# One-bank PSUM accumulators in eight slots, and a reworked kernel tail: final projection, closing norm and output stores

A Trainium2 kernel in Tile, reviewed for correctness before it was run.

## The reference

~~~python
import jax, jax.numpy as jnp
from jax import lax
import numpy as np
D_MODEL = 2048
BATCH = 1
SEQ = 256
DEPTH = 1
DEC_BATCH = 8
DEC_SEQ = 1
PAST_LEN = 2048
PAGE_SIZE = 128
POOL_WIDTH = D_MODEL // 4
POOL_WINDOWS = (2, 4, 8, 16)
POOL_GROUPS = len(POOL_WINDOWS)
POOL_GROUP_DIM = POOL_WIDTH // POOL_GROUPS
POOL_BUF = max(POOL_WINDOWS) - 1
LRU_WIDTH = D_MODEL // 2
LRU_BLOCKS = 8
LRU_BLOCK_DIM = LRU_WIDTH // LRU_BLOCKS
LRU_CONV = 4
LRU_C = 8.0
CONF_WIDTH = D_MODEL // 4
CONF_CONV = 31
D_FF = 4 * D_MODEL
N_BRANCH = 3
IN_COLS = POOL_WIDTH + 2 * LRU_WIDTH + 2 * CONF_WIDTH
EPS = 1e-6
kernel_name = "hybrid_pool_rglru_conformer_step"
def rms_norm(x, g):
    xf = x.astype(jnp.float32)
    y = xf * lax.rsqrt(jnp.mean(xf * xf, axis=-1, keepdims=True) + EPS)
    return (y * g.astype(jnp.float32)).astype(x.dtype)
def layer_norm(x, g, b):
    xf = x.astype(jnp.float32)
    mu = jnp.mean(xf, axis=-1, keepdims=True)
    var = jnp.mean(jnp.square(xf - mu), axis=-1, keepdims=True)
    y = (xf - mu) * lax.rsqrt(var + EPS)
    return (y * g.astype(jnp.float32) + b.astype(jnp.float32)).astype(x.dtype)
def causal_dwconv(buf, x, w, b):
    ext = jnp.concatenate([buf.astype(x.dtype), x], axis=1)
    out = lax.conv_general_dilated(
        ext, w[:, None, :].astype(x.dtype), window_strides=(1,), padding='VALID',
        dimension_numbers=('NWC', 'WIO', 'NWC'), feature_group_count=x.shape[-1])
    k1 = w.shape[0] - 1
    return out + b.astype(x.dtype), ext[:, ext.shape[1] - k1:]
def pool_mixer(u, buf, start_pos, w_grp, scale):
    B, T, P = u.shape
    ext = jnp.concatenate([buf.astype(u.dtype), u], axis=1)
    cs = jnp.cumsum(ext.astype(jnp.float32), axis=1)
    cs = jnp.concatenate([jnp.zeros((B, 1, P), jnp.float32), cs], axis=1)
    end = cs[:, POOL_BUF + 1:POOL_BUF + 1 + T]
    pos = (start_pos + jnp.arange(T)).astype(jnp.float32)
    pooled = []
    for gi, w in enumerate(POOL_WINDOWS):
        sl = slice(gi * POOL_GROUP_DIM, (gi + 1) * POOL_GROUP_DIM)
        s = end[:, :, sl] - cs[:, POOL_BUF + 1 - w:POOL_BUF + 1 - w + T, sl]
        cnt = jnp.minimum(jnp.float32(w), pos + 1.0)
        pooled.append(s / cnt[None, :, None])
    d = jnp.concatenate(pooled, axis=-1) - u.astype(jnp.float32)
    d = d.astype(u.dtype).reshape(B, T, POOL_GROUPS, POOL_GROUP_DIM)
    y = jnp.einsum('btgc,gcd->btgd', d, w_grp).reshape(B, T, P) * scale
    return y, ext[:, ext.shape[1] - POOL_BUF:]
def rg_lru(x, h0, start_pos, w_a, b_a, w_x, b_x, lam):
    B, T, R = x.shape
    xb = x.reshape(B, T, LRU_BLOCKS, LRU_BLOCK_DIM)
    gate_r = jax.nn.sigmoid((jnp.einsum('btnc,ncd->btnd', xb, w_a).reshape(B, T, R) + b_a).astype(jnp.float32))
    gate_i = jax.nn.sigmoid((jnp.einsum('btnc,ncd->btnd', xb, w_x).reshape(B, T, R) + b_x).astype(jnp.float32))
    log_a = -LRU_C * gate_r * jax.nn.softplus(-lam.astype(jnp.float32))
    reset = ((start_pos + jnp.arange(T)) == 0)[None, :, None]
    a = jnp.where(reset, 0.0, jnp.exp(log_a))
    mult = jnp.where(reset, 1.0, jnp.sqrt(-jnp.expm1(2.0 * log_a)))
    bterm = x.astype(jnp.float32) * gate_i * mult
    bterm = bterm.at[:, 0].add(a[:, 0] * h0.astype(jnp.float32))
    def combine(l, r):
        return (l[0] * r[0], r[0] * l[1] + r[1])
    _, h = lax.associative_scan(combine, (a, bterm), axis=1)
    return h, h[:, -1]
def hybrid_layer(x, pool_buf, lru_buf, lru_h, conf_buf, start_pos, W):
    (g_mix, w_in, w_pool_grp, pool_scale, w_pool_br, w_lru_conv, b_lru_conv,
     w_lru_a, b_lru_a, w_lru_x, b_lru_x, lru_lambda, w_lru_br, w_conf_conv,
     b_conf_conv, g_conf, b_conf, w_conf_br, w_gate, b_gate, w_out, g_mlp,
     w_up, w_down) = W
    xn = rms_norm(x, g_mix)
    z = xn @ w_in
    c0 = POOL_WIDTH
    c1 = c0 + LRU_WIDTH
    c2 = c1 + LRU_WIDTH
    c3 = c2 + CONF_WIDTH
    u_pool, u_lru, u_gel, c_a, c_b = z[..., :c0], z[..., c0:c1], z[..., c1:c2], z[..., c2:c3], z[..., c3:]
    y_pool, new_pool = pool_mixer(u_pool, pool_buf, start_pos, w_pool_grp, pool_scale)
    y_pool = y_pool @ w_pool_br
    xc, new_lru_buf = causal_dwconv(lru_buf, u_lru, w_lru_conv, b_lru_conv)
    h, h_last = rg_lru(xc, lru_h, start_pos, w_lru_a, b_lru_a, w_lru_x, b_lru_x, lru_lambda)
    y_lru = (h.astype(x.dtype) * jax.nn.gelu(u_gel, approximate=True)) @ w_lru_br
    v = c_a * jax.nn.sigmoid(c_b)
    vc, new_conf = causal_dwconv(conf_buf, v, w_conf_conv, b_conf_conv)
    y_conf = jax.nn.silu(layer_norm(vc, g_conf, b_conf)) @ w_conf_br
    gates = jax.nn.sigmoid(xn @ w_gate + b_gate)
    g_a, g_b, g_c = jnp.split(gates, N_BRANCH, axis=-1)
    x = x + (g_a * y_pool + g_b * y_lru + g_c * y_conf) @ w_out
    hid = jnp.square(jax.nn.relu(rms_norm(x, g_mlp) @ w_up))
    x = x + hid @ w_down
    return x, new_pool, new_lru_buf, h_last.astype(x.dtype), new_conf
def setup_inputs(seed: int = 0) -> dict:
    key = jax.random.key(seed)
    ks = jax.random.split(key, 40)
    f32 = jnp.float32
    def nrm(k, shape, scale):
        return jax.random.normal(k, shape, f32) * scale
    D, L = D_MODEL, DEPTH
    p = 1.0 / (1.0 + 0.0)
    a0 = jax.random.uniform(ks[0], (L, LRU_WIDTH), f32, 0.9, 0.999)
    s = a0 ** (1.0 / LRU_C)
    lru_lambda = jnp.log(s) - jnp.log1p(-s)
    return {
        "x_prompt": nrm(ks[1], (BATCH, SEQ, D), 1.0),
        "x_sample": nrm(ks[2], (DEC_BATCH, DEC_SEQ, D), 1.0),
        "state_pool": nrm(ks[3], (L, DEC_BATCH, POOL_BUF, POOL_WIDTH), 1.0),
        "state_lru_conv": nrm(ks[4], (L, DEC_BATCH, LRU_CONV - 1, LRU_WIDTH), 1.0),
        "state_lru_h": nrm(ks[5], (L, DEC_BATCH, LRU_WIDTH), 0.5),
        "state_conf_conv": nrm(ks[6], (L, DEC_BATCH, CONF_CONV - 1, CONF_WIDTH), 1.0),
        "g_mix": 1.0 + nrm(ks[7], (L, D), 0.05),
        "w_in": nrm(ks[8], (L, D, IN_COLS), D ** -0.5),
        "w_pool_grp": nrm(ks[9], (L, POOL_GROUPS, POOL_GROUP_DIM, POOL_GROUP_DIM), POOL_GROUP_DIM ** -0.5),
        "pool_scale": 1.0 + nrm(ks[10], (L, POOL_WIDTH), 0.1),
        "w_pool_br": nrm(ks[11], (L, POOL_WIDTH, D), POOL_WIDTH ** -0.5),
        "w_lru_conv": nrm(ks[12], (L, LRU_CONV, LRU_WIDTH), LRU_CONV ** -0.5),
        "b_lru_conv": nrm(ks[13], (L, LRU_WIDTH), 0.02),
        "w_lru_a": nrm(ks[14], (L, LRU_BLOCKS, LRU_BLOCK_DIM, LRU_BLOCK_DIM), LRU_BLOCK_DIM ** -0.5),
        "b_lru_a": nrm(ks[15], (L, LRU_WIDTH), 0.02),
        "w_lru_x": nrm(ks[16], (L, LRU_BLOCKS, LRU_BLOCK_DIM, LRU_BLOCK_DIM), LRU_BLOCK_DIM ** -0.5),
        "b_lru_x": nrm(ks[17], (L, LRU_WIDTH), 0.02),
        "lru_lambda": lru_lambda,
        "w_lru_br": nrm(ks[18], (L, LRU_WIDTH, D), LRU_WIDTH ** -0.5),
        "w_conf_conv": nrm(ks[19], (L, CONF_CONV, CONF_WIDTH), CONF_CONV ** -0.5),
        "b_conf_conv": nrm(ks[20], (L, CONF_WIDTH), 0.02),
        "g_conf": 1.0 + nrm(ks[21], (L, CONF_WIDTH), 0.05),
        "b_conf": nrm(ks[22], (L, CONF_WIDTH), 0.02),
        "w_conf_br": nrm(ks[23], (L, CONF_WIDTH, D), CONF_WIDTH ** -0.5),
        "w_gate": nrm(ks[24], (L, D, N_BRANCH * D), D ** -0.5),
        "b_gate": nrm(ks[25], (L, N_BRANCH * D), 0.02),
        "w_out": nrm(ks[26], (L, D, D), D ** -0.5),
        "g_mlp": 1.0 + nrm(ks[27], (L, D), 0.05),
        "w_up": nrm(ks[28], (L, D, D_FF), D ** -0.5),
        "w_down": nrm(ks[29], (L, D_FF, D), 0.5 * D_FF ** -0.5),
        "g_final": 1.0 + nrm(ks[30], (D,), 0.05),
    }
def reference(x_prompt, x_sample, state_pool, state_lru_conv, state_lru_h, state_conf_conv,
              g_mix, w_in, w_pool_grp, pool_scale, w_pool_br, w_lru_conv, b_lru_conv,
              w_lru_a, b_lru_a, w_lru_x, b_lru_x, lru_lambda, w_lru_br, w_conf_conv,
              b_conf_conv, g_conf, b_conf, w_conf_br, w_gate, b_gate, w_out, g_mlp,
              w_up, w_down, g_final):
    Bp = x_prompt.shape[0]
    dt = x_prompt.dtype
    xp, xs = x_prompt, x_sample
    pool_p, lconv_p, lh_p, cconv_p = [], [], [], []
    pool_s, lconv_s, lh_s, cconv_s = [], [], [], []
    for l in range(DEPTH):
        W = (g_mix[l], w_in[l], w_pool_grp[l], pool_scale[l], w_pool_br[l], w_lru_conv[l],
             b_lru_conv[l], w_lru_a[l], b_lru_a[l], w_lru_x[l], b_lru_x[l], lru_lambda[l],
             w_lru_br[l], w_conf_conv[l], b_conf_conv[l], g_conf[l], b_conf[l], w_conf_br[l],
             w_gate[l], b_gate[l], w_out[l], g_mlp[l], w_up[l], w_down[l])
        xp, a1, a2, a3, a4 = hybrid_layer(
            xp,
            jnp.zeros((Bp, POOL_BUF, POOL_WIDTH), dt),
            jnp.zeros((Bp, LRU_CONV - 1, LRU_WIDTH), dt),
            jnp.zeros((Bp, LRU_WIDTH), dt),
            jnp.zeros((Bp, CONF_CONV - 1, CONF_WIDTH), dt),
            0, W)
        pool_p.append(a1); lconv_p.append(a2); lh_p.append(a3); cconv_p.append(a4)
        xs, b1, b2, b3, b4 = hybrid_layer(
            xs, state_pool[l], state_lru_conv[l], state_lru_h[l], state_conf_conv[l],
            PAST_LEN, W)
        pool_s.append(b1); lconv_s.append(b2); lh_s.append(b3); cconv_s.append(b4)
    y_prompt = rms_norm(xp, g_final)
    y_sample = rms_norm(xs, g_final)
    return (y_prompt, y_sample,
            jnp.stack(pool_p), jnp.stack(lconv_p), jnp.stack(lh_p), jnp.stack(cconv_p),
            jnp.stack(pool_s), jnp.stack(lconv_s), jnp.stack(lh_s), jnp.stack(cconv_s))
_drawn_inputs = setup_inputs
def setup_inputs(seed=0):
    import zlib
    import numpy as np
    out = dict(_drawn_inputs(seed))
    spreads = {}
    factors = {'b_lru_a': 8.0,
     'b_lru_x': 7.645,
     'b_conf_conv': 4.512,
     'g_conf': 3.502,
     'b_conf': 8.0,
     'b_gate': 8.0,
     'g_mlp': 2.914}
    for name, (base, spread) in spreads.items():
        noise = np.random.default_rng([zlib.crc32(name.encode()), seed]).standard_normal(out[name].shape)
        drawn = base * np.exp(spread * noise) if base else spread * noise
        out[name] = __import__('jax').numpy.asarray(drawn.astype(out[name].dtype))
    for name, factor in factors.items():
        out[name] = (out[name] * factor).astype(out[name].dtype)
    return out
~~~

## The kernel before

This version deadlocked:

~~~text
DeadlockException: Deadlock detected!
Tile acc_600 (needed by I-601, InstMatmult from kernel.py::256) is waiting for a slot of tag 'acc' (without tag= or offset=, a tile's tag is its name) of pool 'psum' (bufs=4); all of that tag's slots are held by acc_423, acc_424, acc_425, acc_426.
If the tiles on a line above must be live at the same time, raise bufs= for their tag or give some of them another tag.
  line 1052, in kernel: with tile.TileContext(nc) as tc:
~~~

Parts that the change does not touch are left out, as marked.

~~~python
from contextlib import ExitStack
import numpy as np
import concourse.bass as bass
import concourse.tile as tile
from concourse import mybir
from concourse._compat import with_exitstack
from concourse.masks import make_identity
F32 = mybir.dt.float32
F32R = mybir.dt.float32r
AF = mybir.ActivationFunctionType
ALU = mybir.AluOpType
AX = mybir.AxisListType
P = 128
D = 2048
TP = 256
TS = 8
N = TP + TS
KD = D // P
EPS = 1e-6
LN_EXP = "natural_log_exp_and_others"
ROOT = "abs_reciprocal_sqrt_and_small"
GELU_C = 1.5957691216057308
GELU_K = 0.044715
_PARAMS = [("pool_scale", 4), ("w_lru_conv", 32), ("b_lru_conv", 8), ("b_lru_a", 8),
           ("b_lru_x", 8), ("lru_lambda", 8), ("w_conf_conv", 124), ("b_conf_conv", 4), ("g_conf", 4),
           ("b_conf", 4), ("b_gate", 48), ("g_mlp", 16), ("g_final", 16), ("count", 16)]
PCOL, _at = {}, 0
for _n, _c in _PARAMS:
    PCOL[_n] = (_at, _at + _c)
    _at += _c
NPAR = _at
LAST = 0, 1, 3, 2
TAIL = 376
S_SMALL = 4 * TAIL
S_LC, S_H = S_SMALL, S_SMALL + 256
S_IN = 1824
O_POOL, O_LC, O_CC, O_H = 1824, 1884, 1908, 2028
S_OUT = 2036
PITCH = 640
SKEW = 56
HEAD = N + 512
FIRST = 8
CH = 1024
NRAW = 6
NHI = 4
LRU_AT = ((4, 1), (4, 3), (4, 5), (4, 6))
WARM = 17
LEAD = 4
SINGLE = 16
AHEAD = 3
def first_at(c):
    return KD + c * (2 * N + CH)
def weight_plan():
    groups = [("w_in", 0, 16, m) for m in (1, 2, 0, 3, 4, 6, 5)]
# ... lines 55 to 60 left out
    for q in range(4):
        groups += [("w_up", 0, 16, q * 4 + m) for m in range(4)]
        groups += [("w_down", q * 16, 16, m) for m in range(4)]
    chunks = []
    for gi, (name, _, k, m) in enumerate(groups):
        for c in range(k // 2):
            chunks.append(("dense", gi, c, CH))
            if name == "w_in" and (m, c) in LRU_AT:
                chunks.append(("lru", LRU_AT.index((m, c)), 0, 512))
            if (name, m) == ("w_gate", 0) and c == 3:
                chunks += [("grp", 0, 0, 512), ("none", 0, 0, 0)]
    return groups, chunks
@with_exitstack
def hybrid_step(ctx: ExitStack, tc: tile.TileContext, first, par_in, st_in, wall, y_out, st_out):
    nc = tc.nc
    cpool = ctx.enter_context(tc.tile_pool(name="cpool", bufs=1))
    psum = ctx.enter_context(tc.tile_pool(name="psum", bufs=4, space=bass.MemoryType.PSUM))
    ctx.enter_context(tc.manual_schedule())
    def f(ap):
        return ap.bitcast(F32)
    raw = cpool.tile([P, NRAW, CH], F32, name="raw")
    whi = cpool.tile([P, NHI, CH], F32R, name="whi")
    wlo = cpool.tile([P, NHI, CH], F32R, name="wlo")
    par = cpool.tile([P, NPAR], F32, name="par")
    rstd = cpool.tile([P, N], F32, name="rstd")
    a_all = cpool.tile([P, KD * PITCH], F32R, name="A")
    b_all = [cpool.tile([P, 4 * PITCH], F32, name=f"tmp{i}", tag=f"B{i}") for i in range(4)]
    qtmp = cpool.tile([P, 8 * PITCH], F32, name="qtmp", tag="Q")
    L = cpool.tile([P, 8 * PITCH], F32R, name="L", tag="L")
    X = cpool.tile([P, KD, N], F32, name="X")
    B = [b[:, :8 * N].rearrange("p (a n) -> p a n", a=8) for b in b_all]
    G = cpool.tile([P, 24, N], F32, name="G")
    st = cpool.tile([P, S_OUT - S_SMALL], F32, name="st")
    ones = cpool.tile([P, P], F32, name="ones")
    ones_r = cpool.tile([P, P], F32R, name="ones_r")
    eps = cpool.tile([P, 1], F32, name="eps")
    sp = cpool.tile([P, 16], F32, name="sp")
    gfin = cpool.tile([P, KD], F32, name="gfin")
    def pv(name, i=None, n=1):
        a, b = PCOL[name]
        return par[:, a:b] if i is None else par[:, a + i:a + i + n]
    def part(t, k, a, n):
        at = k * PITCH + SKEW + a
        return t[:, at:at + n]
    def low(t, k):
        return part(t, k, 0, N)
    def high(t, k):
        return part(t, k, N, N)
    def both(t, k):
        return part(t, k, 0, 2 * N)
    def two_of(t, k, a):
        return t[:, k * PITCH:(k + 2) * PITCH].rearrange("p (k c) -> p k c", k=2)[:, :, SKEW + a:SKEW + a + N]
    def lows(t, k):
        return two_of(t, k, 0)
    def highs(t, k):
        return two_of(t, k, N)
    def A(k):
        return high(a_all, k) if k < KD else low(a_all, k - KD)
    def acc():
        return psum.tile([P, 1024], F32, name="acc", tag="acc")
    def tokens(ps):
        return ps[:, TS:TS + N]
    side, joined = cpool.tile([P, 4, TS], F32, name="side"), []
    def join(ps, by_act):
        t = side[:, len(joined) % 4, :]
        joined.append(t)
        if by_act:
            nc.scalar.copy(t, ps[:, :TS])
        else:
            nc.vector.tensor_copy(t, ps[:, :TS])
        nc.vector.tensor_tensor(ps[:, N:N + TS], ps[:, N:N + TS], t, op=ALU.add)
    spare = nc.const_aps.tensor(1.0, [P, 2 * P], dtype=mybir.dt.bfloat16)
    Gf = G.rearrange("p a n -> p (a n)")
    pext = qtmp[:, 2900:2900 + 4 * (15 + TP)].rearrange("p (g n) -> p g n", g=4)
    vext = b_all[3][:, 8 * N - 4 * (30 + TP):8 * N].rearrange("p (g n) -> p g n", g=4)
    done = set()
    groups, chunks = weight_plan()
    n_pairs = len(chunks) // 2
    def dma_pair(p):
        s = (2 * p) % NRAW
        if p >= n_pairs:
            return
        if 2 * p >= SINGLE and chunks[2 * p][3] == chunks[2 * p + 1][3] == CH:
            nc.sync.dma_start(raw[:, s:s + 2, :], wall[p - FIRST // 2].rearrange("p (a c) -> p a c", a=2))
        else:
            for h in range(2):
                if chunks[2 * p + h][3]:
                    dma_part(2 * p + h, 0, chunks[2 * p + h][3])
    def dma_part(c, a, b):
        src = wall[c // 2 - FIRST // 2, :, c % 2 * CH:] if c >= FIRST else first[:, first_at(c) + 2 * N:]
        nc.sync.dma_start(raw[:, c % NRAW, a:b], src[:, a:b])
    head = [b_all[i] for i in (1, 2)]
    gm = head[0]
    def head_at(k):
        return (KD if k < 2 else 0) + k % 2 * HEAD
    def head_x(k):
        return head[k // 2][:, head_at(k):head_at(k) + N]
    def head_w(k):
        return head[k // 2][:, head_at(k) + N:head_at(k) + HEAD]
    def dma_head(k):
        a, b = head_at(k) * (k > 0), head_at(k) + HEAD
        at = KD * (k > 1) + k // 2 * 2 * HEAD
        nc.sync.dma_start(head[k // 2][:, a:b], first[:, at + a:at + b])
    def dma_x(c):
        at = first_at(c)
        nc.sync.dma_start(X[:, 2 * c:2 * c + 2, :], first[:, at:at + 2 * N].rearrange("p (k n) -> p k n", n=N))
    def split(j, half=None):
        if j >= len(chunks) or not chunks[j][3]:
            return
        r, h, lo = raw[:, j % NRAW, :], whi[:, j % NHI, :], wlo[:, j % NHI, :]
        s = slice(0, chunks[j][3])
        if half is not None:
            s = slice(half * 512, half * 512 + 512)
        nc.scalar.copy(h[:, s], r[:, s])
        nc.vector.tensor_tensor(lo[:, s], r[:, s], f(h[:, s]), op=ALU.subtract)
    def head_half(k, h):
        s = slice(k % 2 * 512 + h * 256, k % 2 * 512 + h * 256 + 256)
        return whi[:, k // 2, s], wlo[:, k // 2, s], head_w(k)[:, h * 256:h * 256 + 256]
    def cast_head(k, h):
        hi, _, w = head_half(k, h)
        nc.scalar.copy(hi, w)
    def rest_head(k, h):
        hi, lo, w = head_half(k, h)
        nc.vector.tensor_tensor(lo, w, f(hi), op=ALU.subtract)
    ALIKE = (False, N, 2 * N), (True, N, 2 * N), (False, 0, N)
    MIXED = (False, TP, 2 * N), (True, N, 2 * N), (False, 0, TP)
    TURNED = MIXED[1], MIXED[0], MIXED[2]
    def turned(gi, c, kt, m):
        return gi >= 31 and groups[gi][2] == 16 and groups[gi][0] != groups[gi - 1][0] and 8 * c + 4 * kt + m in (0, 13)
    def mm(ps, hi, lo, x, what, start, stop=False):
        low_w, a, b = what
        o = TS + N - (b - a) if b > N else TS
        nc.tensor.matmul(ps[:, o:o + b - a], lo if low_w else hi, x[:, a:b], start=start, stop=stop,
                         skip_group_check=True)
    def mm3(ps, hi, lo, x, first, last, form):
        for k in range(3):
            mm(ps, hi, lo, x, form[k], first and k == 0, last and k == 2)
    queues = {"lru": [], "pool": [], "conf": []}
    ready_at = dict.fromkeys(queues, 0)
# ... lines 200 to 202 left out
    delayed = []
    def stage(q, eng, cost, fns, gap=1):
        queues[q].append([eng, cost, list(fns), gap])
    def need(q, flag):
# ... lines 207 to 235 left out
    def spend(**kw):
        for e, c in kw.items():
            credit[e] -= c
    def inverse_root(dst, ps, scale, t):
        nc.scalar.preload_act_table_set(LN_EXP)
        nc.scalar.activation(dst, ps, AF.Ln, bias=eps, scale=scale)
# ... lines 242 to 314 left out
    def softplus():
# ... lines 316 to 334 left out
        eng.tensor_scalar(sp[:, 8:16], t2, -8.0, 0.0, op0=ALU.mult, op1=ALU.add)
    def small(at, n):
        return st[:, at - S_SMALL:at - S_SMALL + n]
    tails = [b[:, 8 * N:8 * N + TAIL] for b in b_all]
# ... lines 339 to 344 left out
    XC = G[:, 0:8, :]
    W = 15 + TP
    TM, GEL, RA, _ = B
    H = RA
    l_at = []
    def LH():
        if not l_at:
            l_at.append(cpool.tile([P, 8 * PITCH], F32R, name="LH", tag="L"))
# ... lines 353 to 367 left out
    def lru_conv(cts):
        w0 = PCOL["w_lru_conv"][0]
        cs = slice(cts[0], cts[0] + len(cts))
        def first(ct):
            w = w0 + 4 * ct + 3
            nc.scalar.activation(XC[:, ct, :TP], el[:, ct, 3:], AF.Identity, bias=pv("b_lru_conv", ct),
                                 scale=par[:, w:w + 1])
        def product(ct, k, dst):
            w = w0 + 4 * ct + k
            nc.scalar.activation(dst[:, ct - cts[0], :TP], el[:, ct, k:k + TP], AF.Copy, scale=par[:, w:w + 1])
# ... lines 378 to 386 left out
    def lru_conv_sample():
# ... lines 388 to 397 left out
        stage("lru", "dve", 0.5, [sums])
    def stage_split(q, n, hi, lo, x, gap=1):
        stage(q, "act", 0.65, [lambda i=i: nc.scalar.copy(hi(i), x(i)) for i in range(n)])
        stage(q, "dve", 0.71, [lambda i=i: nc.vector.tensor_tensor(lo(i), x(i), f(hi(i)), op=ALU.subtract)
# ... lines 402 to 420 left out
    def lru_tail():
        S = []
        def scratch():
            scr = cpool.tile([P, 8 * PITCH], F32, name="lscr", tag="L")
# ... lines 425 to 429 left out
        def reset():
            nc.gpsimd.memset(TM[:, :, 0:1], 1.0)
            nc.gpsimd.memset(RA[:, :, 0:1], 0.0)
        def root(c):
            if not S:
                scratch()
            nc.scalar.activation(S[0][:, two(c), :], TM[:, two(c), :], AF.Sqrt)
        def wide(c, dst, x):
            nc.vector.scalar_tensor_tensor(dst[:, two(c), :], RA[:, two(c), :], 1.0, x[:, two(c), :],
                                           op0=ALU.add, op1=ALU.mult)
# ... lines 440 to 468 left out
    def gelu(c0):
        cs = (c0, c0 + 1)
        def times(c, dst, t):
            nc.vector.tensor_tensor(dst[:, two(c), :], dst[:, two(c), :], t[:, two(c), :], op=ALU.mult)
        def act(c, src, func, **kw):
# ... lines 474 to 480 left out
    CT = G[:, 12:16, :]
    SG = G[:, 16:20, :]
    VC = G[:, 20:24, :]
# ... lines 484 to 496 left out
    def conf():
        wc = PCOL["w_conf_conv"][0]
        g4 = range(4)
        def start(ct):
            nc.scalar.activation(VC[:, ct, :TP], vext[:, ct, 30:], AF.Identity, bias=pv("b_conf_conv", ct),
                                 scale=par[:, wc + 31 * ct + 30:wc + 31 * ct + 31])
        def product(ct, k, dst):
            w = wc + 31 * ct + k
            nc.scalar.activation(dst[:, ct, :TP], vext[:, ct, k:k + TP], AF.Copy, scale=par[:, w:w + 1])
# ... lines 506 to 523 left out
        def halves():
            total_fold(high(Q(), 4), CT[:, 1, :], CT[:, 0, :])
        def wide(i):
            return CT[:, i, None, :].to_broadcast([P, 2, N])
        def act(ct):
# ... lines 529 to 571 left out
    DU = G[:, 8:12, :]
    q_at = []
    def Q():
        if not q_at:
            q_at.append(cpool.tile([P, 8 * PITCH], F32R, name="Q", tag="Q"))
# ... lines 577 to 616 left out
    M = []
    def bpart(k):
        if not M:
            M.extend(cpool.tile([P, 4 * PITCH], F32R, name=f"xn2{i}", tag=f"B{i}") for i in range(4))
# ... lines 621 to 629 left out
    def gate_evac(br, g, m, ps):
        assert {"b_term", "grp"} <= done and (br != 1 or g % 2 == 0 or "lru" in done) and ("conf" in done or br < 2 or g < 3)
        t = gate_tile(br, g, m)
        nc.vector.tensor_tensor(t, ps[:, :N], rstd, op=ALU.mult)
        def rest():
            nc.scalar.activation(t, t, AF.Sigmoid, bias=pv("b_gate", br * 16 + g * 4 + m))
            spend(act=0.5)
        spend(dve=0.43)
        later(1 + m // 2, rest)
    def branch_evac(br, g, m, ps):
        assert "grp" in done and (br < 1 or "lru" in done) and (br < 2 or "conf" in done)
        t = gate_tile(br, g, m)
        k = g * 4 + m
        nc.vector.tensor_tensor(t, ps[:, :N], t, op=ALU.mult)
        spend(dve=0.43)
        if br == 1:
            nc.gpsimd.tensor_tensor(partial(k), t, gate_tile(0, g, m), op=ALU.add)
            spend(pool=0.8)
        if br == 2:
            nc.gpsimd.tensor_tensor(t, t, partial(k), op=ALU.add)
            spend(pool=0.8)
            later_split(A(k), A(16 + k), t, 3, 1)
    def later_split(hi, lo, x, n, gap):
        def one():
            nc.scalar.copy(hi, x)
            spend(act=0.4)
        def other():
            nc.vector.tensor_tensor(lo, x, f(hi), op=ALU.subtract)
            spend(dve=0.35)
        later(n, one)
        later(n + gap, other)
    sq2 = G[:, 20, :]
    def out_evac(m, whole):
        into_x(m, whole)
        spend(dve=0.4)
        hi, lo = high(*bpart(m)), low(*bpart(m))
        def one():
            nc.scalar.activation(hi, X[:, m, :], AF.Copy, scale=pv("g_mlp", m))
            square_add(m)
            spend(act=0.8)
        def other():
            nc.vector.scalar_tensor_tensor(lo, X[:, m, :], pv("g_mlp", m), f(hi),
                                           op0=ALU.mult, op1=ALU.subtract)
            spend(dve=0.35)
        later(m % 4 // 2, one)
        later(m % 4 // 2 + 1, other)
        if m == KD - 1:
            later(4, lambda: total_fold(high(LH(), 0), G[:, 10, :], sq2))
            later(6, lambda: rms_close(high(LH(), 0)))
    def square_add(m):
        t = sq2 if m == 0 else G[:, 21 + m % 3, :]
        nc.scalar.activation(t, X[:, m, :], AF.Square)
        if m:
            nc.gpsimd.tensor_tensor(sq2, sq2, t, op=ALU.add)
    def hid(q, k):
        if q % 2 == 0:
            return a_all, k
        return (LH() if k < 8 else Q()), k % 8
    def up_evac(q, m, ps):
        hi, lo = high(*hid(q, m)), low(*hid(q, m))
        t = G[:, m % 8, :]
        nc.vector.scalar_tensor_tensor(t, ps[:, :N], 0.0, rstd, op0=ALU.max, op1=ALU.mult)
        spend(dve=0.4)
        def one():
            nc.scalar.activation(t, t, AF.Square)
            nc.scalar.copy(hi, t)
            spend(act=0.8)
        def other():
            nc.vector.tensor_tensor(lo, t, f(hi), op=ALU.subtract)
            spend(dve=0.35)
        later(1 + m % 4 // 2, one)
        later(2 + m % 4 // 2, other)
    ident = G[:, 12, :P]
    EARLY, NE = slice(P, N), N - P
    LATE = slice(0, P)
    wide = {}
    squares = {KD - 1: G[:, 23, :], KD - 2: G[:, 11, :]}
    last_gain = G[:, 13, :2 * P]
    def apart(x):
        return x.rearrange("p (h n) -> p h n", h=2)
    def early_mm(ps, hi, lo, x, first, last):
        o = ps[:, :N + NE]
        both_sums = bass.AP(o.tensor, o.offset, [o.ap[0], [N, 2], [1, NE]])
        nc.tensor.matmul(both_sums, hi, apart(x)[:, :, EARLY], start=first, stop=False, skip_group_check=True)
        nc.tensor.matmul(ps[:, NE:NE + N], lo, x[:, N:], start=False, stop=last, skip_group_check=True)
    def plus(m, s, ps):
        nc.vector.tensor_tensor(X[:, m, s], X[:, m, s], ps, op=ALU.add)
    def gain(m, s):
        nc.scalar.activation(X[:, m, s], X[:, m, s], AF.Copy, scale=gfin[:, m:m + 1])
    def last_group(i, c, rhs, fn):
        t, k0 = c // 2, c % 2 * 8
        m = KD - 4 + LAST[t]
        if k0 == 0:
            wide[t] = acc()
        ps = wide[t]
        for k in range(k0, k0 + 8):
            s = slice((k - k0) * P, (k - k0 + 1) * P)
            hi, lo = whi[:, i % NHI, s], wlo[:, i % NHI, s]
            if c < 4:
                mm3(ps, hi, lo, rhs(k), k == 0, k == 15, MIXED)
            else:
                early_mm(ps, hi, lo, rhs(k), k == 0, k == 15)
        if c % 2 and t < 2:
            fn(t, ps)
        elif c == 5:
            plus(m, slice(0, N), ps[:, NE:NE + N])
            plus(m, EARLY, ps[:, :NE])
            nc.scalar.activation(squares[m][:, EARLY], X[:, m, EARLY], AF.Square)
            nc.gpsimd.tensor_tensor(sq2[:, EARLY], sq2[:, EARLY], squares[m][:, EARLY], op=ALU.add)
            gain(m, EARLY)
        elif c == 7:
            end(i, rhs)
    def end(i, rhs):
        assert i % NHI == 1 and NHI == 4
        m, fac, tn = KD - 2, G[:, 10, :], G[:, 9, :]
        unit = {}
        out = [cpool.tile([P, 4 * PITCH], F32, name=f"y{h}", tag=f"B{h}") for h in range(2)]
        turned, early, late = acc(), acc(), acc()
        pair = turned[:, :2 * P]
        halves = whi.rearrange("p (a b) c -> p a b c", a=2)
        own, rest, both_sq = late[:, 1:2], tn[:, 1:2], tn[:, 2:3]
        def early_sum(t, k):
            nc.tensor.matmul(early[:, :NE], ones, t[:, EARLY], start=k == 0, stop=k == 1)
        def residual(m, first, last):
            nc.tensor.matmul(turned[:, (m - KD + 2) * P:(m - KD + 3) * P], X[:, m, LATE], ident, start=first,
                             stop=last, skip_group_check=True)
        def late_rows(a, b):
            for k in range(a, b):
                w = halves[:, :, k // 8, k % 8 * P:k % 8 * P + P]
                for at in (0, N):
                    nc.tensor.matmul(apart(pair), rhs(k)[:, at:at + P], w, start=False, stop=False,
                                     skip_group_check=True)
        def root(dst, x, bias=0.0, scale=1.0):
            nc.scalar.activation(dst, x, AF.Abs_reciprocal_sqrt, bias=bias, scale=scale)
        def early_factor():
            s, r, t = early[:, :NE], rstd[:, EARLY], tn[:, EARLY]
            nc.vector.tensor_tensor(t, s, r, op=ALU.mult)
            nc.vector.tensor_tensor(t, t, r, op=ALU.mult)
            nc.vector.scalar_tensor_tensor(fac[:, EARLY], t, -3.0, r, op0=ALU.add, op1=ALU.mult)
        def late_factor():
            r = rstd[:, 0:1]
            nc.vector.scalar_tensor_tensor(both_sq, own, 1.0 / D, rest, op0=ALU.mult, op1=ALU.add)
            nc.vector.scalar_tensor_tensor(both_sq, both_sq, r, r, op0=ALU.mult, op1=ALU.mult)
            nc.vector.scalar_tensor_tensor(fac[:, 0:1], both_sq, -3.0, r, op0=ALU.add, op1=ALU.mult)
        def early_out(a, n):
            to = out[1][:, a * NE:(a + n) * NE]
            nc.vector.tensor_tensor(to.rearrange("p (k n) -> p k n", k=n), X[:, a:a + n, EARLY],
                                    fac[:, None, EARLY].to_broadcast([P, n, NE]), op=ALU.mult)
            nc.sync.dma_start(y_out[:, D + a * NE:D + (a + n) * NE], to)
        def turn(a, n):
            u = unit[a] = acc()
            for k in range(n):
                nc.tensor.transpose(u[:, k * P:(k + 1) * P], X[:, a + k, LATE], ident)
        def scale(eng, u, a, n):
            to, x, by = out[0][:, a * P:(a + n) * P], unit[u][:, (a - u) * P:(a - u + n) * P], fac[:, 0:1]
            if eng is nc.vector:
                nc.vector.tensor_scalar(to, x, by, None, op0=ALU.mult)
            else:
                nc.scalar.activation(to, x, AF.Copy, scale=by)
        def store(a, n):
            nc.sync.dma_start(y_out[:, a * P:(a + n) * P], out[0][:, a * P:(a + n) * P])
        ps = wide[3]
        early_sum(sq2, 0)
        nc.tensor.matmul(late[:, :1], sq2[:, LATE], ones[:, :1], start=True, stop=True)
        nc.scalar.copy(rest, late[:, :1])
        residual(m + 1, True, False)
        plus(m, EARLY, ps[:, N:N + NE])
        plus(m, EARLY, ps[:, :NE])
        x = X[:, m, EARLY]
        nc.vector.tensor_tensor(squares[m][:, EARLY], x, x, op=ALU.mult)
        gain(m, EARLY)
        plus(m, LATE, ps[:, NE:NE + P])
        late_rows(0, 3)
        early_sum(squares[m], 1)
        root(rstd[:, EARLY], early[:, :NE])
        late_rows(3, 16)
        residual(m, False, True)
        early_factor()
        for a, n in ((0, 2), (2, 4), (6, 4), (10, 4), (14, 2)):
            early_out(a, n)
        for a, n in ((0, 4), (4, 4), (8, 4), (12, 2)):
            turn(a, n)
        nc.scalar.activation(G[:, 14, :2 * P], pair, AF.Square, accum_out=own)
        root(rstd[:, 0:1], own, rest, 1.0 / D)
        late_factor()
        scale(nc.scalar, 0, 0, 2)
        scale(nc.vector, 0, 2, 2)
        store(0, 2)
        store(2, 2)
        scale(nc.scalar, 4, 4, 4)
        store(4, 4)
        nc.vector.scalar_tensor_tensor(out[0][:, 14 * P:D], pair, fac[:, 0:1], last_gain, op0=ALU.mult, op1=ALU.mult)
        scale(nc.vector, 12, 12, 2)
        store(12, 4)
        scale(nc.scalar, 8, 8, 4)
        store(8, 4)
    def add_side(m, whole):
        x = X[:, m, TP:]
        nc.vector.tensor_tensor(x, x, whole[:, :TS], op=ALU.add)
    def into_x(m, whole):
        nc.vector.tensor_tensor(X[:, m, :], X[:, m, :], tokens(whole), op=ALU.add)
        add_side(m, whole)
    def down_evac(q, m, whole):
        into_x(m, whole)
        spend(dve=0.4)
        if q == 3:
            def rest():
                square_add(m)
                if m == 0:
                    nc.gpsimd.tensor_scalar(sq2, sq2, 1.0, EPS * D / P, op0=ALU.mult, op1=ALU.add)
                nc.scalar.activation(X[:, m, :], X[:, m, :], AF.Copy, scale=gfin[:, m:m + 1])
            later(0 if m >= KD - 4 else 1 + m % 4 // 2, rest)
    def group(gi):
        name, k0, _, m = groups[gi]
        if name == "w_in":
            def rhs(i):
                return both(a_all, i)
            fn = {0: pool_evac, 1: lru_x_copy, 2: lambda c, p: lru_x_evac(4 + c, p), 3: gel_evac,
                  4: lambda c, p: gel_evac(4 + c, p), 5: ca_evac, 6: cb_evac}[m]
            return rhs, fn
        if name == "w_gate":
            return (lambda i: both(a_all, i)), (lambda c, p: gate_evac(m // 4, m % 4, c, p))
        if name == "w_pool_br":
            assert "grp" in done
            return (lambda i: both(Q(), i)), (lambda c, p: branch_evac(0, m, c, p))
        if name == "w_lru_br":
            assert "lru" in done
            return (lambda i: both(LH(), i)), (lambda c, p: branch_evac(1, m, c, p))
        if name == "w_conf_br":
            assert "conf" in done
            return (lambda i: both(Q(), 4 + i)), (lambda c, p: branch_evac(2, m, c, p))
        if name == "w_out":
            return (lambda i: both(a_all, i)), (lambda c, p: out_evac(m * 4 + c, p))
        if name == "w_up":
            return (lambda i: both(*bpart(i))), (lambda c, p: up_evac(m // 4, (m % 4) * 4 + c, p))
        q = k0 // 16
        return (lambda i: both(*hid(q, i))), (lambda c, p: down_evac(q, m * 4 + c, p))
    def after(gi):
        name, _, _, m = groups[gi]
        if name == "w_in":
            if m == 2:
# ... lines 871 to 875 left out
                mark("lru", "xc")
            elif m == 5:
                conf()
            elif m == 0:
                pooling()
            elif m in (3, 4):
                if m == 4:
                    gelu(0)
# ... lines 884 to 887 left out
    def by_operand(i, kt, rhs, pss):
        x = rhs(2 * i + kt)
        for k in (0, 2, 1):
            for m in range(4):
                s = slice(kt * 512 + m * P, kt * 512 + (m + 1) * P)
                mm(pss[m], whi[:, i % NHI, s], wlo[:, i % NHI, s], x, ALIKE[k], i == kt == k == 0)
    def tile_mm(i, c, kt, m, rhs, pss, stop, form=MIXED):
        s = slice(kt * 512 + m * P, kt * 512 + (m + 1) * P)
        mm3(pss[m], whi[:, i % NHI, s], wlo[:, i % NHI, s], rhs(2 * c + kt), c == 0 and kt == 0, stop,
            form)
    for k in range(4):
# ... lines 899 to 908 left out
    for c in (6, 7):
        dma_x(c)
        dma_part(c, 0, CH)
    pss = None
    for i, ch in enumerate(chunks):
        now[0] = i
        if i < 5:
            x_tile(2 * i + 6)
            x_tile(2 * i + 7)
        for half in (0, 1) if i < 2 else (None,):
            split(i + AHEAD, half)
        if i == 12:
            softplus()
            again = first[:, KD:KD + 4 * HEAD].rearrange("p (k c) -> p k c", k=4)[:, :, :N]
            nc.sync.dma_start(X[:, 0:4, :], again)
            nc.vector.tensor_scalar(gfin, pv("g_final"), -0.5, None, op0=ALU.mult)
        if i % 2 == 0:
            dma_pair((i + 8) // 2)
        if i == 2:
            nc.sync.dma_start(par, par_in[:, :NPAR])
            nc.sync.dma_start(small(S_SMALL, S_IN - S_SMALL), st_in[:, S_SMALL:])
        if 13 <= i < 17:
            state_move(i - 13, lambda t, s: nc.sync.dma_start(t, st_in[:, s]))
        kind, gi, c, _ = ch
        if kind == "dense":
            rhs, fn = group(gi)
            name = groups[gi][0]
            n = groups[gi][2] // 2
            if gi == len(groups) - 1:
                last_group(i, c, rhs, fn)
            else:
                if c == 0:
                    pss = [acc() for _ in range(4)]
                for kt in range(2):
                    if i < LEAD:
                        by_operand(i, kt, rhs, pss)
                    for m in range(4 * (i < LEAD), 4):
                        tile_mm(i, c, kt, m, rhs, pss, c == n - 1 and kt == 1,
                                TURNED if gi and turned(gi, c, kt, m) else MIXED)
                if c == n - 1:
                    for m in range(4):
                        if name not in ("w_out", "w_down"):
                            join(pss[m], name in ("w_in", "w_conf_br"))
                        fn(m, pss[m] if name in ("w_out", "w_down") else tokens(pss[m]))
                    after(gi)
        elif kind == "lru":
            for j in range(2):
                lru_gate_mm(2 * gi + j, i, j)
            if gi == 3:
                lru_tail()
        elif kind == "grp":
            grp_mm(i)
        if i == len(chunks) - 64:
            make_identity(nc, ident)
            nc.sync.dma_start(last_gain, par_in[:, NPAR:])
        if i == len(chunks) - 32:
            nc.scalar.activation(last_gain, last_gain, AF.Copy, scale=-0.5)
        if i == len(chunks) - 4:
            nc.scalar.preload_act_table_set(ROOT)
        if 136 <= i < 140:
            state_move(i - 136, lambda t, s: nc.sync.dma_start(st_out[:, s], t))
        if i == 140:
            nc.sync.dma_start(st_out[:, S_SMALL:], st)
        if 5 <= i < 9:
            x_squares(i - 5)
        if i == 9:
            later(0, x_sum)
        if i == 12:
            later(0, x_rms)
        run_bg()
    while delayed:
        now[0] += 1
        run_bg()
    assert not any(queues.values())
    ps = acc()
    nc.tensor.matmul(ps[:, :2 * N], whi[:, 0, :P], both(a_all, 0), start=True, stop=True, skip_group_check=True)
def _vec(a):
    return a.reshape(-1, P).T
def _taps(a):
    k, c = a.shape
    return a.reshape(k, c // P, P).transpose(2, 1, 0).reshape(P, -1)
def _rows(a, pad):
    b, r, c = a.shape
    out = np.zeros((P, c // P, b, r + pad), a.dtype)
    out[..., :r] = a.reshape(b, r, c // P, P).transpose(3, 2, 0, 1)
    return out.reshape(P, -1)
def _stream(w):
    groups, chunks = weight_plan()
    out = np.zeros((len(chunks) // 2, P, 2, CH), w["w_in"].dtype)
    blocks = np.stack([w["w_lru_a"], w["w_lru_x"]], 1)
    for i, (kind, gi, c, n) in enumerate(chunks):
        if kind == "dense":
            name, k0, _, m = groups[gi]
            if gi == len(groups) - 1:
                k0, at = k0 + c % 2 * 8, m * 512 + LAST[c // 2] * P
                a = w[name][k0 * P:(k0 + 8) * P, at:at + P].reshape(8, P, P)
            else:
                a = w[name][(k0 + 2 * c) * P:(k0 + 2 * c + 2) * P, m * 512:(m + 1) * 512].reshape(2, P, 512)
        elif kind == "lru":
            a = blocks[2 * gi:2 * gi + 2].reshape(4, P, P)
        elif kind == "grp":
            a = w["w_pool_grp"]
        else:
            continue
        out[i // 2, :, i % 2, :n] = a.transpose(1, 0, 2).reshape(P, n)
    return out.reshape(-1, P, 2 * CH)
def kernel(**inputs):
# ... lines 1016 to 1021 left out
    for n, _ in _PARAMS:
        if n == "count":
            par.append(np.broadcast_to(count, (P, 16)))
        elif n in ("w_lru_conv", "w_conf_conv"):
            par.append(_taps(a[n][0]))
        else:
            par.append(_vec(a[n].reshape(-1)))
    par.append(np.broadcast_to(a["g_final"].reshape(-1)[-2 * P:], (P, 2 * P)))
    par = np.ascontiguousarray(np.concatenate(par, 1))
    big = np.concatenate([_rows(a["state_pool"][0], 1).reshape(P, 4, -1),
                          _rows(a["state_conf_conv"][0], 1).reshape(P, 4, -1)], 2).reshape(P, -1)
    st = np.ascontiguousarray(np.concatenate([big, _rows(a["state_lru_conv"][0], 1),
                                              _rows(a["state_lru_h"][0][:, None, :], 0)], 1))
    wall = _stream({n: a[n][0] for n in ("w_in", "w_pool_grp", "w_pool_br", "w_lru_a", "w_lru_x", "w_lru_br",
                                         "w_conf_br", "w_gate", "w_out", "w_up", "w_down")})
    x = list(tok.reshape(N, KD, P).transpose(1, 2, 0))
    w = wall[:FIRST // 2].reshape(FIRST // 2, P, 2, 2, 512).transpose(0, 2, 3, 1, 4).reshape(KD, P, 512)
    first = [_vec(a["g_mix"][0])]
    for k in range(4):
        first += [x[k], w[k]]
    for k in range(4, KD, 2):
        first += [x[k], x[k + 1], w[k], w[k + 1]]
    first = np.ascontiguousarray(np.concatenate(first, 1))
    wall = np.ascontiguousarray(wall[FIRST // 2:])
    nc = _bacc.Bacc("TRN2", target_bir_lowering=False, num_devices=1, dynamic_dma_scratch_size=1024)
    arrays = {"first_dram": first, "par_dram": par, "st_dram": st, "wall_dram": wall}
    args = [nc.dram_tensor(n, v.shape, mybir.dt.from_np(v.dtype), kind="ExternalInput").ap()
            for n, v in arrays.items()]
    args.append(nc.dram_tensor("y_dram", (P, 2 * D + KD * TS), F32, kind="ExternalOutput").ap())
    args.append(nc.dram_tensor("so_dram", (P, S_OUT), F32, kind="ExternalOutput").ap())
    with tile.TileContext(nc) as tc:
        hybrid_step(tc, *args)
    r = _run(nc, [arrays], core_ids=[0])
    y, so = r.results[0]["y_dram"], r.results[0]["so_dram"]
    rest = y[:, D:].reshape(P, KD, N - P).transpose(2, 1, 0).reshape(N - P, D)
    yp = np.ascontiguousarray(np.concatenate([y[:, :D], rest[:TP - P]]))[None]
    ys = np.ascontiguousarray(rest[TP - P:])[:, None]
    tails = so[:, :S_SMALL].reshape(P, 4, TAIL)
    def rows_s(v, c, k):
        v = v.reshape(P, c, TS, k)[..., 1:]
        return np.ascontiguousarray(v.transpose(2, 3, 1, 0).reshape(1, TS, k - 1, c * P))
    def rows_p(at, c, k):
        v = so[:, at:at + c * k].reshape(P, c, k)
        return np.ascontiguousarray(v.transpose(2, 1, 0).reshape(1, 1, k, c * P))
    h_s = np.ascontiguousarray(so[:, S_H:S_H + 64].reshape(P, 8, TS).transpose(2, 1, 0).reshape(1, TS, 1024))
# ... lines 1067 to 1070 left out
~~~

## The change

The change turns the shared accumulator from four two-bank tiles into eight one-bank tiles, so that side sums can run while four dense accumulators are open. It drops the trailing 528-column matmul and the halved, negated copy of the final gain, and writes the Newton step as r·(1.5 − 0.5·s·r²) instead. In the tail, the last output tile keeps its high-weight and low-weight products in separate banks, so that the vector engine can start adding one while the other is still being produced. The late-row products, early stores and final scalings are reordered over the engines to shorten the end of the kernel.

~~~diff
--- before.py
+++ after.py
@@ -73,9 +73,9 @@
 @with_exitstack
 def hybrid_step(ctx: ExitStack, tc: tile.TileContext, first, par_in, st_in, wall, y_out, st_out):
     nc = tc.nc
     cpool = ctx.enter_context(tc.tile_pool(name="cpool", bufs=1))
-    psum = ctx.enter_context(tc.tile_pool(name="psum", bufs=4, space=bass.MemoryType.PSUM))
+    psum = ctx.enter_context(tc.tile_pool(name="psum", bufs=8, space=bass.MemoryType.PSUM))
     ctx.enter_context(tc.manual_schedule())
     def f(ap):
         return ap.bitcast(F32)
     raw = cpool.tile([P, NRAW, CH], F32, name="raw")
@@ -94,9 +94,8 @@
     ones = cpool.tile([P, P], F32, name="ones")
     ones_r = cpool.tile([P, P], F32R, name="ones_r")
     eps = cpool.tile([P, 1], F32, name="eps")
     sp = cpool.tile([P, 16], F32, name="sp")
-    gfin = cpool.tile([P, KD], F32, name="gfin")
     def pv(name, i=None, n=1):
         a, b = PCOL[name]
         return par[:, a:b] if i is None else par[:, a + i:a + i + n]
     def part(t, k, a, n):
@@ -116,9 +115,9 @@
         return two_of(t, k, N)
     def A(k):
         return high(a_all, k) if k < KD else low(a_all, k - KD)
     def acc():
-        return psum.tile([P, 1024], F32, name="acc", tag="acc")
+        return psum.tile([P, 512], F32, name="acc", tag="acc")
     def tokens(ps):
         return ps[:, TS:TS + N]
     side, joined = cpool.tile([P, 4, TS], F32, name="side"), []
     def join(ps, by_act):
@@ -706,30 +705,43 @@
     squares = {KD - 1: G[:, 23, :], KD - 2: G[:, 11, :]}
     last_gain = G[:, 13, :2 * P]
     def apart(x):
         return x.rearrange("p (h n) -> p h n", h=2)
-    def early_mm(ps, hi, lo, x, first, last):
+    def early_high(ps, hi, x, first):
         o = ps[:, :N + NE]
         both_sums = bass.AP(o.tensor, o.offset, [o.ap[0], [N, 2], [1, NE]])
         nc.tensor.matmul(both_sums, hi, apart(x)[:, :, EARLY], start=first, stop=False, skip_group_check=True)
+    def early_mm(ps, hi, lo, x, first, last):
+        early_high(ps, hi, x, first)
         nc.tensor.matmul(ps[:, NE:NE + N], lo, x[:, N:], start=False, stop=last, skip_group_check=True)
+    def last_early(i, k0, high_ps, low_ps, rhs):
+        hi, lo = whi[:, i % NHI, :], wlo[:, i % NHI, :]
+        for k in range(8):
+            early_high(high_ps, hi[:, k * P:(k + 1) * P], rhs(k0 + k), k0 + k == 0)
+        for k in range(8):
+            nc.tensor.matmul(low_ps[:, :N], lo[:, k * P:(k + 1) * P], rhs(k0 + k)[:, N:], start=k0 + k == 0,
+                             stop=k0 + k == 15, skip_group_check=True)
     def plus(m, s, ps):
         nc.vector.tensor_tensor(X[:, m, s], X[:, m, s], ps, op=ALU.add)
     def gain(m, s):
-        nc.scalar.activation(X[:, m, s], X[:, m, s], AF.Copy, scale=gfin[:, m:m + 1])
+        nc.scalar.activation(X[:, m, s], X[:, m, s], AF.Copy, scale=pv("g_final", m))
     def last_group(i, c, rhs, fn):
         t, k0 = c // 2, c % 2 * 8
         m = KD - 4 + LAST[t]
         if k0 == 0:
             wide[t] = acc()
+            if t == 3:
+                wide["low"] = acc()
         ps = wide[t]
         for k in range(k0, k0 + 8):
             s = slice((k - k0) * P, (k - k0 + 1) * P)
             hi, lo = whi[:, i % NHI, s], wlo[:, i % NHI, s]
             if c < 4:
                 mm3(ps, hi, lo, rhs(k), k == 0, k == 15, MIXED)
-            else:
+            elif c < 6:
                 early_mm(ps, hi, lo, rhs(k), k == 0, k == 15)
+        if c >= 6:
+            last_early(i, k0, ps, wide["low"], rhs)
         if c % 2 and t < 2:
             fn(t, ps)
         elif c == 5:
             plus(m, slice(0, N), ps[:, NE:NE + N])
@@ -746,36 +758,37 @@
         out = [cpool.tile([P, 4 * PITCH], F32, name=f"y{h}", tag=f"B{h}") for h in range(2)]
         turned, early, late = acc(), acc(), acc()
         pair = turned[:, :2 * P]
         halves = whi.rearrange("p (a b) c -> p a b c", a=2)
-        own, rest, both_sq = late[:, 1:2], tn[:, 1:2], tn[:, 2:3]
+        own, rest, both_sq = tn[:, 0:1], tn[:, 1:2], tn[:, 2:3]
         def early_sum(t, k):
             nc.tensor.matmul(early[:, :NE], ones, t[:, EARLY], start=k == 0, stop=k == 1)
-        def residual(m, first, last):
-            nc.tensor.matmul(turned[:, (m - KD + 2) * P:(m - KD + 3) * P], X[:, m, LATE], ident, start=first,
-                             stop=last, skip_group_check=True)
+        def residual(m):
+            nc.tensor.matmul(turned[:, (m - KD + 2) * P:(m - KD + 3) * P], X[:, m, LATE], ident, start=False,
+                             stop=False, skip_group_check=True)
         def late_rows(a, b):
             for k in range(a, b):
                 w = halves[:, :, k // 8, k % 8 * P:k % 8 * P + P]
                 for at in (0, N):
-                    nc.tensor.matmul(apart(pair), rhs(k)[:, at:at + P], w, start=False, stop=False,
+                    nc.tensor.matmul(apart(pair), rhs(k)[:, at:at + P], w, start=k == at == 0, stop=k == 15 and at > 0,
                                      skip_group_check=True)
-        def root(dst, x, bias=0.0, scale=1.0):
-            nc.scalar.activation(dst, x, AF.Abs_reciprocal_sqrt, bias=bias, scale=scale)
+        def early_mean():
+            nc.scalar.activation(rstd[:, EARLY], early[:, :NE], AF.Abs_reciprocal_sqrt)
         def early_factor():
             s, r, t = early[:, :NE], rstd[:, EARLY], tn[:, EARLY]
             nc.vector.tensor_tensor(t, s, r, op=ALU.mult)
-            nc.vector.tensor_tensor(t, t, r, op=ALU.mult)
-            nc.vector.scalar_tensor_tensor(fac[:, EARLY], t, -3.0, r, op0=ALU.add, op1=ALU.mult)
+            nc.vector.scalar_tensor_tensor(t, t, -0.5, r, op0=ALU.mult, op1=ALU.mult)
+            nc.vector.scalar_tensor_tensor(fac[:, EARLY], t, 1.5, r, op0=ALU.add, op1=ALU.mult)
         def late_factor():
             r = rstd[:, 0:1]
-            nc.vector.scalar_tensor_tensor(both_sq, own, 1.0 / D, rest, op0=ALU.mult, op1=ALU.add)
+            nc.scalar.activation(r, own, AF.Abs_reciprocal_sqrt, bias=rest)
+            nc.vector.tensor_scalar(both_sq, own, rest, -0.5, op0=ALU.add, op1=ALU.mult)
             nc.vector.scalar_tensor_tensor(both_sq, both_sq, r, r, op0=ALU.mult, op1=ALU.mult)
-            nc.vector.scalar_tensor_tensor(fac[:, 0:1], both_sq, -3.0, r, op0=ALU.add, op1=ALU.mult)
-        def early_out(a, n):
+            nc.vector.scalar_tensor_tensor(fac[:, 0:1], both_sq, 1.5, r, op0=ALU.add, op1=ALU.mult)
+        def early_out(a, n, eng=nc.vector):
             to = out[1][:, a * NE:(a + n) * NE]
-            nc.vector.tensor_tensor(to.rearrange("p (k n) -> p k n", k=n), X[:, a:a + n, EARLY],
-                                    fac[:, None, EARLY].to_broadcast([P, n, NE]), op=ALU.mult)
+            eng.tensor_tensor(to.rearrange("p (k n) -> p k n", k=n), X[:, a:a + n, EARLY],
+                              fac[:, None, EARLY].to_broadcast([P, n, NE]), op=ALU.mult)
             nc.sync.dma_start(y_out[:, D + a * NE:D + (a + n) * NE], to)
         def turn(a, n):
             u = unit[a] = acc()
             for k in range(n):
@@ -787,43 +800,44 @@
             else:
                 nc.scalar.activation(to, x, AF.Copy, scale=by)
         def store(a, n):
             nc.sync.dma_start(y_out[:, a * P:(a + n) * P], out[0][:, a * P:(a + n) * P])
-        ps = wide[3]
-        early_sum(sq2, 0)
-        nc.tensor.matmul(late[:, :1], sq2[:, LATE], ones[:, :1], start=True, stop=True)
-        nc.scalar.copy(rest, late[:, :1])
-        residual(m + 1, True, False)
+        ps, low = wide[3], wide["low"]
+        plus(m, EARLY, ps[:, :NE])
         plus(m, EARLY, ps[:, N:N + NE])
-        plus(m, EARLY, ps[:, :NE])
+        plus(m, EARLY, low[:, EARLY])
         x = X[:, m, EARLY]
         nc.vector.tensor_tensor(squares[m][:, EARLY], x, x, op=ALU.mult)
+        plus(m, LATE, low[:, LATE])
         gain(m, EARLY)
-        plus(m, LATE, ps[:, NE:NE + P])
-        late_rows(0, 3)
+        late_rows(0, 2)
+        nc.tensor.matmul(late[:, :1], sq2[:, LATE], ones[:, :1], start=True, stop=True)
+        early_sum(sq2, 0)
         early_sum(squares[m], 1)
-        root(rstd[:, EARLY], early[:, :NE])
-        late_rows(3, 16)
-        residual(m, False, True)
+        residual(m + 1)
+        residual(m)
+        early_mean()
+        nc.scalar.copy(rest, late[:, :1])
         early_factor()
-        for a, n in ((0, 2), (2, 4), (6, 4), (10, 4), (14, 2)):
-            early_out(a, n)
+        late_rows(2, 16)
+        early_out(0, 2)
+        early_out(2, 4)
+        early_out(14, 2, nc.gpsimd)
+        early_out(6, 4)
+        early_out(10, 4)
         for a, n in ((0, 4), (4, 4), (8, 4), (12, 2)):
             turn(a, n)
-        nc.scalar.activation(G[:, 14, :2 * P], pair, AF.Square, accum_out=own)
-        root(rstd[:, 0:1], own, rest, 1.0 / D)
+        nc.scalar.activation(G[:, 14, :2 * P], pair, AF.Square, scale=D ** -0.5, accum_out=own)
         late_factor()
         scale(nc.scalar, 0, 0, 2)
-        scale(nc.vector, 0, 2, 2)
+        scale(nc.vector, 4, 4, 4)
         store(0, 2)
-        store(2, 2)
-        scale(nc.scalar, 4, 4, 4)
-        store(4, 4)
+        scale(nc.scalar, 0, 2, 2)
+        store(2, 6)
         nc.vector.scalar_tensor_tensor(out[0][:, 14 * P:D], pair, fac[:, 0:1], last_gain, op0=ALU.mult, op1=ALU.mult)
+        scale(nc.scalar, 8, 8, 4)
         scale(nc.vector, 12, 12, 2)
-        store(12, 4)
-        scale(nc.scalar, 8, 8, 4)
-        store(8, 4)
+        store(8, 8)
     def add_side(m, whole):
         x = X[:, m, TP:]
         nc.vector.tensor_tensor(x, x, whole[:, :TS], op=ALU.add)
     def into_x(m, whole):
@@ -836,9 +850,9 @@
             def rest():
                 square_add(m)
                 if m == 0:
                     nc.gpsimd.tensor_scalar(sq2, sq2, 1.0, EPS * D / P, op0=ALU.mult, op1=ALU.add)
-                nc.scalar.activation(X[:, m, :], X[:, m, :], AF.Copy, scale=gfin[:, m:m + 1])
+                nc.scalar.activation(X[:, m, :], X[:, m, :], AF.Copy, scale=pv("g_final", m))
             later(0 if m >= KD - 4 else 1 + m % 4 // 2, rest)
     def group(gi):
         name, k0, _, m = groups[gi]
         if name == "w_in":
@@ -920,9 +934,8 @@
         if i == 12:
             softplus()
             again = first[:, KD:KD + 4 * HEAD].rearrange("p (k c) -> p k c", k=4)[:, :, :N]
             nc.sync.dma_start(X[:, 0:4, :], again)
-            nc.vector.tensor_scalar(gfin, pv("g_final"), -0.5, None, op0=ALU.mult)
         if i % 2 == 0:
             dma_pair((i + 8) // 2)
         if i == 2:
             nc.sync.dma_start(par, par_in[:, :NPAR])
@@ -960,10 +973,8 @@
             grp_mm(i)
         if i == len(chunks) - 64:
             make_identity(nc, ident)
             nc.sync.dma_start(last_gain, par_in[:, NPAR:])
-        if i == len(chunks) - 32:
-            nc.scalar.activation(last_gain, last_gain, AF.Copy, scale=-0.5)
         if i == len(chunks) - 4:
             nc.scalar.preload_act_table_set(ROOT)
         if 136 <= i < 140:
             state_move(i - 136, lambda t, s: nc.sync.dma_start(st_out[:, s], t))
@@ -979,10 +990,8 @@
     while delayed:
         now[0] += 1
         run_bg()
     assert not any(queues.values())
-    ps = acc()
-    nc.tensor.matmul(ps[:, :2 * N], whi[:, 0, :P], both(a_all, 0), start=True, stop=True, skip_group_check=True)
 def _vec(a):
     return a.reshape(-1, P).T
 def _taps(a):
     k, c = a.shape
~~~

## The check

The check is the build for the chip, then a run in the instruction-level simulator with its race detector on. The run must end, and the outputs must be finite and agree with the reference within bounds. The ways it can end:

A. it passes
B. a data race: two accesses to the same memory (SBUF, PSUM or DRAM) that nothing orders, a PSUM bank conflict among them
C. a semaphore race: a wait that different increments can meet, or an increment or clear that is not ordered with a wait and can change what the wait sees
D. deadlock or hang: instructions wait on each other for ever, whether the build finds the cycle, the simulator stops, or the run times out
E. NaN or inf turns up in an output or on the way
F. wrong values: finite, but they differ from the reference by more than the check allows
G. a read of memory that was never written or still holds another tile's data, or an access out of bounds
H. the build refuses the kernel: no space, an operand or instruction that the hardware rules do not allow, or a check of the builder such as low-precision accumulation
I. the chip stops the program with an error

## The review, before the run

**PSUM slots.** `psum.tile([P, 512], F32)` is 2 KiB per partition, one bank, and `bufs=8` uses exactly eight banks. The old failure was a fifth accumulator needed while four stayed open. A dense group still holds four, which leaves four for side work such as `x_rms`.

In the tail, `wide[0]` to `wide[2]` are evacuated by c=5. `wide[3]` and `wide["low"]` live until the `plus` calls, and `late` and `early` end at `copy(rest, ...)` and `early_factor`. At the turns the live set is `turned` plus four `unit` tiles, five of eight. No tile's first write waits on a later access.

**Column bounds.** The widest shown uses are 272 (`MIXED`), 400 (`N + NE` = 264 + 136) and 512 (four transposes). All fit one bank. The only shown 528-column write is the removed one.

**The split accumulators.** `early_high` writes columns 0:136 (high weight × low activation) and 264:400 (high × high). `low_ps[:, :N]` holds low weight × high activation for all 264 tokens. Each bank gets one `start` at k0+k = 0. `end` reads exactly `ps[:, :NE]`, `ps[:, N:N + NE]`, `low[:, EARLY]` and `low[:, LATE]`; the unwritten 136:264 of `ps` is never read.

**`turned`.** `start=k == at == 0` is true once and that matmul covers all 256 columns, so the bank's bits are cleared and then set before `residual` adds with `start=False`. The PSUM page of the Trainium skill states this overwrite-then-add behaviour. The last late row is issued after both residuals and carries the stop. `residual(m)` follows `plus(m, LATE, low[:, LATE])` in code, and Tile orders the read after it.

**Weights still resident.** The last chunk has i % 4 == 1, so c=4..7 sit in slots 2, 3, 0, 1. `halves` then gives tile 14 from slots 0/1 and tile 15 from 2/3, matching `pair`. `split(i + AHEAD)` returns past the end, so nothing overwrites them.

**Numerics.** Early: t = −0.5·s·r², fac = (t + 1.5)·r. Late: `Square` with scale D^-0.5 makes `own` a mean, and `rest` already carries the 1/D and eps terms. Then (own + rest)·(−0.5)·r² + 1.5, times r. All three −0.5 gain factors (`gfin`, `last_gain`, and through them the −3 form) go together. `par` is never rewritten in the code shown, so `pv("g_final", m)` is valid at the end.

**Small scratch.** `own`, `rest` and `both_sq` are columns 0, 1 and 2 of `tn`; `early_factor` uses 128:264. `fac[:, 0:1]` and `fac[:, EARLY]` are disjoint.

**Squares.** `squares[m]` is formed before `gain(m, EARLY)`. `sq2[:, LATE]` holds tiles 0 to 13, and `pair` supplies 14 and 15.

**Stores.** Blocks 0–2, 4–8, 2–4, 14–16, 8–12 and 12–14 are all written before the stores (0,2), (2,6), (8,8) that need them. Early ranges 0, 2, 14, 6, 10 cover sixteen tiles once. The GpSimd call reads and writes only SBUF.

**Engine order.** Every tail instruction depends only on earlier ones in the code, so there is no cycle. ACT and DVE share no bank unordered: both readers of `early` are ordered through `rstd`, both readers of `pair` through `fac`, and each `unit` has one reader engine.

**Names.** `low` becomes local in `end`, and nothing in `end` calls the outer `low()`. The outer `both` and `hid` are unaffected.

**Least trusted place.** The `wide[3]` group is never given a stop, because `early_high` always passes `stop=False`. Its bank may later take transposes that carry no visible skip flag. The stop flag has no effect in hardware, and `skip_group_check=True` is set. The older forms already read columns that only unstopped matmuls wrote, for example `ps[:, :NE]` after `early_mm`. Secondary doubt goes to accumulator use in the lines not shown.

Chances: A 0.84, B 0.03, C 0.01, D 0.04, E 0.01, F 0.03, G 0.01, H 0.03, I 0.00.

Forecast: A.

## The result

The version passed the check. It also gave the right result on a Trainium2 chip.

## Why

**Slots.** The earlier try decides what had to change. There, `acc_423` to `acc_426` held all four slots of tag `acc`. `acc_600`, first written by the matmul at line 256, got none.

By number the four holders were created first and the waiter after them. The build called it a deadlock, so their release could not come before that matmul. Line 256 is left out, so the exact pairing in the code is inferred.

Four tiles of 1024 fp32 were two banks each, which is all eight banks. The count could rise only if the tiles shrank. `psum.tile([P, 512], F32, name="acc", tag="acc")` with `bufs=8` does both: four open dense accumulators now leave four slots.

**The tail's slots.** From c=6 on it writes nine tiles: `wide[3]`, `wide["low"]`, `turned`, `late`, `early` and four `unit` tiles. The last readers of `wide[3]` and `wide["low"]` are the `plus` calls. Those of `late` and `early` are `nc.scalar.copy(rest, late[:, :1])` and `early_factor()`. All stand before the first `turn`, so the ninth tile finds a freed slot.

**Width.** Dense forms reach column 272, the tail reaches `N + NE` = 400, and four transposes fill 512. The removed closing matmul wrote `ps[:, :2 * N]`, 528 columns. Left in, it would have asked for more columns than the new tile has. In `early_high` the partition step is `o.ap[0]`, so the narrower tile carries through to the hand-built pattern.

**Split sums.** `early_high` writes columns 0:136 and 264:400 of `wide[3]`. The low-weight product writes 0:264 of its own bank. The reads match: `ps[:, :NE]`, `ps[:, N:N + NE]`, `low[:, EARLY]`, `low[:, LATE]`. The old read `ps[:, NE:NE + P]` in `end` would now hit columns never written in that tile. The change replaces it with `low[:, LATE]`.

**`turned`.** `start=k == at == 0` holds for one matmul, which covers all 256 columns of `pair`. The PSUM page of the Trainium skill says a start clears the bank's written-bits and overwrites, and later matmuls add. Starting on both values of `at` at k=0 would have discarded the first product. Issuing a residual before `late_rows(0, 2)` would have lost that residual.

`residual(m)` comes after `plus(m, LATE, low[:, LATE])`. The other order would have dropped the low-weight product from the late rows of tile 14.

**Numbers.** The old factor was (s·r² − 3)·r, with −0.5 folded into `gfin` and `last_gain`. The new one is (1.5 − 0.5·s·r²)·r with plain gains. All three gain sites changed: both uses of `gfin`, and the scaling of `last_gain`. One left behind would have scaled its tiles by −0.5.

On the late side, `scale=D ** -0.5` inside `Square` makes `own` a mean, as `rest` already was. That `rest` is a mean also shows in the old call `root(rstd[:, 0:1], own, rest, 1.0 / D)`, which scaled only `own`.

**Engine sharing.** `early` is read by ACT, then by DVE, joined through `rstd`. `pair` is read by ACT, then by DVE, joined through `fac`. Each `unit` bank has one reading engine. Moving `own` to `tn[:, 0:1]` frees `late` after one read.

**Not settled.** The pass covers the whole version; no run leaves a part out. The uses of `acc` in the left-out lines, and the margin of the value check, are known only through the pass.

## On a chip

By the PSUM page of the Trainium skill, two engines in one bank and quadrant at once raise an error on hardware, and written-bits persist from earlier kernels; a simulator pass alone does not prove real timing or that starting state harmless. This version gave the right result on a Trainium2 chip, so neither showed in that run; no other run or timing is shown.

## The review in hindsight

The forecast was right. The deciding step was the slot count: one bank per tile, eight slots, four held by a dense group, and in the tail "`turned` plus four `unit` tiles, five of eight", with the last readers of `wide[3]`, `wide["low"]`, `late` and `early` placed before the turns. The column ranges of the split accumulators and the start flag of `turned` were checked against the reads and writes, and they hold.

The place named as least trusted, the `wide[3]` group that never gets a stop, did no harm. The review itself gave the reason: `skip_group_check=True` is set and the flag has no effect in hardware.

One step was thin. "leaves four for side work" does not count how many side accumulators are open at once. The printed code does not allow that count, so only the run closes it.

## What to carry to other kernels

When a PSUM pool runs out of slots, count banks per tile before raising `bufs`: halving the tile width is what made room for twice the slots here. After narrowing, check the widest column of every use, and remove or split those that no longer fit. When a constant factor moves from one place to another, list every place that carried it and see that all change together. When a sum is split over two banks, match each read range to a written range, and check that each bank's part of the sum has one start, on all the partitions it uses, before anything adds to it.
